# A change to a kernel

A Trainium2 kernel in raw Bass. Each change is traced through the code before it is run; then its result is given, and at the end why.

## The inputs

From the reference program:

~~~python
D_MODEL = 1024
BATCH = 1
SEQ = 256
DEPTH = 2
GRID_W = 64
CTX_LEN = 256
N_MIXERS = 3
N_MOD = 9
FFN_HIDDEN = 256 * ((8 * D_MODEL + 767) // 768)
FFN_RESIDUAL = 0.5
DN_HEAD_DIM = 128
DN_HEADS = D_MODEL // DN_HEAD_DIM
DN_CONV = 5
DN_CHUNK = 64
SWA_HEAD_DIM = 64
SWA_HEADS = D_MODEL // SWA_HEAD_DIM
SWA_KV_HEADS = SWA_HEADS // 4
WINDOW = 128
ATTN_BLOCK = 128
RET_HEADS = 4
RET_QK_DIM = D_MODEL // RET_HEADS
RET_V_DIM = 2 * RET_QK_DIM
RET_CHUNK = 128
ROPE_BASE = 10000.0
EPS = 1e-6
D_RNN = 1024
RNN_BLOCKS = 16
RNN_BLOCK = D_RNN // RNN_BLOCKS
CONV_WIDTH = 4
LRU_C = 8.0
N_HEADS = 16
QK_NOPE = 64
QK_ROPE = 32
V_HEAD = 64
Q_LORA = 384
KV_LORA = 256
ROPE_THETA = 10000.0
Q_BLOCK = 128
D_MIX = N_HEADS * V_HEAD
IN_WIDTH = 2 * D_RNN + Q_LORA + KV_LORA + QK_ROPE + 2 * D_MIX
D_FF = 3 * D_MODEL
FFN_CONV_WIDTH = 3
ALPHA = (2 * DEPTH) ** 0.25
BETA = (8 * DEPTH) ** -0.25
NEG_INF = -1e30
_drawn_inputs = setup_inputs
def setup_inputs(seed=0):
    out = dict(first_inputs(seed))
    for name, value in second_inputs(seed + 1).items():
        if name != "x":
            out[name + "_2"] = value
    return out
def setup_inputs(seed=0):
    import zlib
    import numpy as np
    out = dict(_drawn_inputs(seed))
    spreads = {}
    factors = {'norm_g': 6.241,
     'dn_o_gain': 8.0,
     'swa_q_gain': 8.0,
     'swa_k_gain': 8.0,
     'swa_sink': 8.0,
     'conv_b_2': 4.044,
     'gx_b_2': 8.0,
     'ga_b_2': 8.0,
     'q_norm_g_2': 8.0,
     'kv_norm_g_2': 8.0,
     'ffn_conv_b_2': 6.07}
    for name, (base, spread) in spreads.items():
        noise = np.random.default_rng([zlib.crc32(name.encode()), seed]).standard_normal(out[name].shape)
        drawn = base * np.exp(spread * noise) if base else spread * noise
        out[name] = __import__('jax').numpy.asarray(drawn.astype(out[name].dtype))
    for name, factor in factors.items():
        out[name] = (out[name] * factor).astype(out[name].dtype)
    return out
~~~

## The kernel

This version passes the check below. Parts that the changes do not touch are left out, as marked.

~~~python
from contextlib import ExitStack
import numpy as np
import concourse.bass as bass
from concourse import mybir
F32 = mybir.dt.float32
F32R = mybir.dt.float32r
I32 = mybir.dt.int32
ALU = mybir.AluOpType
ACT = mybir.ActivationFunctionType
AX = mybir.AxisListType
P = 128
D = 1024
DC = D // P
CTX = 256
SEQ = 256
T = CTX + SEQ
DEPTH = 2
RING = 4
# ... lines 19 to 27 left out
CK = 128
LEVELS = 7
QUAD = 4
SH, SKV, SD = 16, 4, 64
WINDOW = 128
RC, FC2, CW, FCW = 8, 24, 4, 3
# ... lines 34 to 37 left out
GELU_C = float(np.sqrt(2.0 / np.pi))
# ... lines 39 to 48 left out
for _l in range(DEPTH):
    STREAMS += [(f"mla_r{_l}", 4, 2048), (f"mla_in{_l}", 15, 2048), (f"rnn_gate{_l}", 1, 2048), (f"mla_uq{_l}", 4, 1152),
                (f"mla_uk{_l}", 1, 2048), (f"mla_uv{_l}", 1, 2048),
                (f"mla_out{_l}", 4, 2048), (f"up{_l}", 24, 2048), (f"down{_l}", 16, 1536)]
WHOLE = ("ada", "rnn_gate", "mla_uq", "mla_uk", "mla_uv")
BASE, SPLIT = {}, {}
_n = _m = 0
for _name, _slots, _w in STREAMS:
    BASE[_name] = _n
    _n += _slots
    if not _name.startswith(WHOLE):
# ... lines 60 to 65 stand in the diff
X_FIRST = 80
UNITS = 12
MOD_IN = {(0, 0): 0, (0, 1): 1, (2, 0): 2, (2, 1): 3, (3, 0): 4}
HEAD_UNITS = 8
PARAMS = [("ada_b", 288), ("norm_g", 96), ("dn_conv", 120), ("dn_a", 64), ("dn_dt", 64), ("dn_gain", 1),
          ("q_gain", 1), ("k_gain", 1), ("sink", 16), ("conv_w", 64), ("conv_b", 16), ("gx_b", 16), ("ga_b", 16),
          ("lam", 16), ("qn_g", 6), ("kvn_g", 4), ("ln1_g", 16), ("ln1_b", 16), ("ln2_g", 16), ("ln2_b", 16),
          ("fc_w", 288), ("fc_b", 96), ("cond", 16)]
POFF = {}
_n = 0
for _name, _w in PARAMS:
    POFF[_name] = _n
    _n += _w
NPARAM = _n
# ... lines 80 to 144 left out
def build(nc, A, out):
    es = ExitStack()
    with es:
        def sem(name):
            return es.enter_context(nc.semaphore(name))
# ... lines 150 to 160 left out
        ring = sb("ring", [P, RING, SLOT])
        big = sb("big", [P, 24 * T])
        core = sb("core", [P, 30 * 512])
        ring_lo = at_byte("ring_lo", [P, RING, SLOT], place["ring"], F32R)
        h_lo = at_byte("h_lo", [P, DC, T], place["h"], F32R)
        hid_r = at_byte("hid_r", [P, 24 * T], place["big"], F32R)
        h_hi = at_byte("h_hi", [P, DC, T], place["core"] + 4 * 7168, F32R)
        w_hi = at_byte("w_hi", [P, 2, SLOT], place["core"] + 4 * 11264, F32R)
        x_r = at_byte("x_r", [P, DC, T], place["x"], F32R)
        zbuf = sb("zbuf", [P, 8 * T])
        par = sb("par", [P, NPARAM])
# ... lines 172 to 178 left out
        psum = [es.enter_context(nc.psum_tensor(f"bank{i}", [P, BANK], F32)) for i in range(8)]
        OUT_BANK, STAT, MISC = 4, 6, 7
        def p_(name, a=0, n=None):
            o = POFF[name] + a
            return par[:, o:o + (PW[name] - a if n is None else n)]
# ... lines 184 to 194 left out
        hid2 = core[:, 3072:4096].rearrange("p (b t) -> p b t", b=2)
        std = core[:, 0:512]
        rstd = core[:, 512:1024]
        ada_pair = core[:, 4096:6144].rearrange("p (b f) -> p b f", b=4)
        ada_ev = core[:, 4096:4608].rearrange("p (b f) -> p b f", b=2)
        ada_w = zbuf[:, 0:2 * SLOT].rearrange("p (b f) -> p b f", b=2)
        tanh2 = core[:, 1024:2048].rearrange("p (b t) -> p b t", b=2)
        swu2 = core[:, 2048:3072].rearrange("p (b t) -> p b t", b=2)
        def late(name, a=0, n=None):
            o = LOFF[name] + a
            return zbuf[:, o:o + (LW[name] - a if n is None else n)]
        sqk = big[:, 0:10 * T].rearrange("p (c t) -> p c t", t=T)
        svt = big[:, 10 * T:12 * T].rearrange("p (c f) -> p c f", f=256)
        stage_q = core[:, 13312:13312 + 2 * 512].rearrange("p (b t) -> p b t", b=2)
        stage_v = core[:, 14336:14336 + 2 * 256].rearrange("p (b c f) -> p b c f", b=2, c=2)
        logit = core[:, 0:1024].rearrange("p (b t) -> p b t", b=2)
        expo = core[:, 1024:2048].rearrange("p (b t) -> p b t", b=2)
        probt = core[:, 2048:3072].rearrange("p (b t) -> p b t", b=2)
        small = core[:, 14848:14848 + 8 * 8].rearrange("p (n u) -> p n u", n=8)
# ... lines 214 to 221 left out
        mhid_hi, mhid_lo = by8(hid_r[:, 0:FC2 * SEQ]), by8(hid_r[:, FC2 * SEQ:2 * FC2 * SEQ])
        mq = by8(core[:, 3072:3072 + 4096])
        mk = by8(core[:, 7168:7168 + 4096])
        mtmp = core[:, 11264:13312]
        lat_sq = by8(core[:, 0:1280])
        lat_std = core[:, 1280:1792]
        lat_r = core[:, 1792:2304]
        rx, ra = core[:, 3072:5120], core[:, 5120:7168]
        rdec, re2, rth = core[:, 7168:9216], core[:, 9216:11264], core[:, 11264:13312]
        hlow, hhigh = h[:, :, 0:SEQ], h[:, :, SEQ:T]
# ... lines 232 to 240 stand in the diff
        ttmp = core[:, 4096:5120].rearrange("p (b t) -> p b t", b=2)
        sqh = core[:, 5120:5120 + 4 * 512].rearrange("p (b t) -> p b t", b=4)
        dstd = core[:, 7168:7168 + 8 * 512].rearrange("p (b t) -> p b t", b=8)
        grec = core[:, 11264:11264 + 4 * 512].rearrange("p (b t) -> p b t", b=4)
        TOK_G, TOK_BETA, TOK_GC, TOK_EGC, TOK_BEG, TOK_T1, TOK_T2, TOK_T3 = range(8)
        def tokv(n):
            return tok[:, n, :]
        QN = ["K", "V", "TG", "TB", "DT", "EG", "QD", "LT", "M0", "M1", "X", "XT", "Y", "KD", "S"]
        quad = [{q: core[:, (s * len(QN) + n) * 512:(s * len(QN) + n + 1) * 512].rearrange("p (h t) -> p h t", h=QUAD)
# ... lines 250 to 254 left out
        landed = [sem(f"landed{i}") for i in range(RING)]
# ... lines 256 to 259 left out
        slots_used = sem("slots_used")
# ... lines 261 to 315 left out
        uq_done = sem("uq_done")
        uk_done = sem("uk_done")
        uv_done = sem("uv_done")
        kb_done = sem("kb_done")
        merged = sem("merged")
        ln_mean = sem("ln_mean")
        ln_cent = sem("ln_cent")
        ln_sq = sem("ln_sq")
# ... lines 324 to 330 stand in the diff
        h2_done = sem("h2_done")
        dn = {}
        for nm in ("staged", "gr", "kq", "eg", "d", "dt", "dtm", "lt", "qg", "xt0", "mt", "xtr", "ttok", "x0", "toks",
                   "y", "yc", "z", "xu", "wt", "nw", "vmm", "vn", "end", "state"):
            dn[nm] = [sem(f"dn_{nm}{s}") for s in range(2)]
        class Steps:
            def __init__(self, eng, s):
                self.eng, self.s, self.n = eng, s, 0
            def __call__(self, ins):
                self.n += 1
                ins.then_inc(self.s, 1)
                self.eng.wait_ge(self.s, self.n)
            def mark(self, ins):
                self.n += 1
                ins.then_inc(self.s, 1)
                return self.n
            def until(self, n):
                self.eng.wait_ge(self.s, n)
            def reset(self):
                self.until(self.n)
                self.eng.sem_clear(self.s)
                self.n = 0
            def last(self, ins):
                self(ins)
                self.eng.sem_clear(self.s)
                self.n = 0
        def over_slots(eng, slots, body, apart=0):
            full = (slots - apart) // RING
            if full > 1:
                with eng.Fori(0, full) as i:
                    for u in range(RING):
                        body(i * RING + u, i, u)
                rest = range(full * RING, slots)
            else:
                rest = range(slots)
            for n in rest:
                body(n, n // RING, n % RING)
        def landed_slot(eng, name, i, u):
            k = BASE[name] + u
            eng.wait_ge(landed[k % RING], 16 * (i + (k // RING + 1)))
            return k % RING
        H_SPLITS = ["k0", "k1", "dn_out", "k2", "k3", "k4", "swa_out", "k5"] \
            + [f"{n}{l}" for l in range(DEPTH) for n in ("mla_in", "mla_out", "up")]
# ... lines 374 to 377 left out
        def high_part(name, u, a, b):
            k = (SPLIT[name] + u) % (4 if name.startswith(DEEP) else 2)
# ... lines 380 to 385 left out
        def pieces(name, u):
            w = WIDTH[name]
            whole = w // 256 * 256
            if (SPLIT[name] + u) % 4 < 2 or not name.startswith(DEEP) or whole == w:
# ... lines 390 to 393 left out
        def used(name, n):
            return BASE[name] + n + 1
        block = es.enter_context(nc.Block())
        @block.sync
        def _(sp):
            for name, slots, width in STREAMS:
                def load(n, i, u, name=name, width=width):
                    k = BASE[name] + u
                    if not (name == "ada" and isinstance(n, int) and n < RING):
                        sp.wait_ge(slots_used, n + (BASE[name] - RING + 1))
                    sp.dma_start(ring[:, k % RING, 0:width], A[name][n, :, :]).then_inc(landed[k % RING], 16)
                if name == "ada":
                    sp.dma_start(x[:, :, :], A["x_t"]).then_inc(x_in, 16)
                    for n in range(RING):
                        load(n, 0, n)
                    with sp.Fori(1, slots // RING) as i:
                        for u in range(RING):
                            load(i * RING + u, i, u)
                else:
                    over_slots(sp, slots, load)
# ... lines 414 to 417 left out
        def _(pe):
            def weights(eng, name, i, u):
# ... lines 420 to 422 left out
                eng.wait_ge(lo_done, i * RING + (k + 1))
# ... lines 424 to 445 left out
            def ada_head(n):
                w = weights(pe, "ada", n // RING, n % RING)
                bank = n // 2 if n < HEAD_UNITS else 4 + (n - HEAD_UNITS) // 2
                partials(psum[bank][:, (n % 2) * 256:(n % 2) * 256 + 256], w).then_inc(slots_used, 1)
# ... lines 450 to 455 left out
            def ada_part(m, h, b):
                pe.wait_ge(ada_landed[b], h * 16 + (16 * (UNITS // 2 * m) + 16))
                partials(psum[STAT][:, 0:256], ada_w[:, b, :]).then_inc(ada_mm, 1)
# ... lines 459 to 464 left out
            def ffn(f, k, t0):
                l, half = divmod(f, 2)
                for hf in range(2):
                    name = f"w1_{l}{half}{hf}"
                    def up(n, i, u, name=name, hf=hf):
# ... lines 470 to 479 left out
                        mm.then_inc(slots_used, 1)
# ... lines 481 to 490 left out
            def project_out(name, base, src, kc, parts, t0, s0=None, m=None, ready=None):
                s0 = t0 if s0 is None else s0
                s1 = s0 + T - t0
                def slot(n, i, u):
# ... lines 495 to 511 left out
                    mm.then_inc(slots_used, 1)
# ... lines 513 to 515 left out
            def delta_in(k):
                def slot(n, i, u):
                    w = weights(pe, "dn_in", i, u)
                    for q in range(2):
                        bank = (2 * u + q) % 4
# ... lines 521 to 525 left out
                    mm.then_inc(slots_used, 1)
# ... lines 527 to 532 left out
                mm.then_inc(slots_used, 1)
# ... lines 534 to 635 left out
            def window(k):
                for n in range(5):
# ... lines 638 to 647 left out
                    mm.then_inc(slots_used, 1)
# ... lines 649 to 654 left out
                mm.then_inc(slots_used, 1)
# ... lines 656 to 705 left out
            def block2(l):
                def rnn_in(n):
# ... lines 708 to 716 left out
                    mm.then_inc(slots_used, 1)
                for n in range(4):
                    rnn_in(n)
                def proj(n, i, u):
# ... lines 721 to 727 left out
                    mm.then_inc(slots_used, 1)
# ... lines 729 to 744 left out
                pe.matmul(psum[MISC][:, 0:1], ones, eps, start=True, stop=True).then_inc(slots_used, 1)
                pe.wait_ge(ml_n, l + 1)
                pe.wait_ge(rl_dve, 4 * (l + 1))
                for n in range(4):
# ... lines 749 to 758 left out
                    mm.then_inc(slots_used, 1)
# ... lines 760 to 768 left out
                pe.matmul(psum[MISC][:, 0:1], ones, eps, start=True, stop=True).then_inc(slots_used, 1)
# ... lines 770 to 777 left out
                pe.matmul(psum[MISC][:, 0:1], ones, eps, start=True, stop=True).then_inc(slots_used, 1)
# ... lines 779 to 796 left out
                def up(n, i, u):
                    w = weights(pe, f"up{l}", i, u)
                    pe.wait_ge(h2_done, n + (FC2 * l + 1))
                    for q in range(2):
                        for c in range(DC):
                            chunk_ready(f"up{l}", u == 0 and q == 0, c)
# ... lines 803 to 805 left out
                    mm.then_inc(slots_used, 1)
                over_slots(pe, FC2, up)
                project_out(f"down{l}", X_FIRST + 2 * DC * l + DC, (mhid_hi, mhid_lo), 12, 2, CTX, 0,
                            ready=(h2_done, 4 + FC2 * l))
                layer_norm(2 * l + 1)
            def mla_scores(i, u):
                b, e = u // 2, u % 2
                keys = lambda n: mk[0:96, bass.ds(i * 4 + u, 1), 0:n].rearrange("p a t -> p (a t)")
# ... lines 814 to 816 left out
            def mla_values(u):
                b, r = u // 2, u % 2
                dst = psum[4 + u % 2][64 * r:64 * r + 64, :]
                v = lambda c: stage_v[:, b, c, r * VH:(r + 1) * VH]
                pe.matmul(dst[:, 0:P], v(0), probt[:, u % 2, 0:P], start=True, stop=True)
                pe.matmul(dst[:, P:2 * P], v(0), probt[:, u % 2, P:2 * P], start=True, stop=False)
                pe.matmul(dst[:, P:2 * P], v(1), probt[:, u % 2, 2 * P:3 * P], start=False, stop=True).then_inc(at["o"], 1)
            def layer_norm(m):
                for c in range(DC):
                    pe.wait_ge(x_done, CREDIT + X_FIRST + DC * m + c + 1)
                    mm = pe.matmul(psum[STAT][:, 0:SEQ], ones, x[:, c, CTX:T], start=(c == 0), stop=(c == DC - 1))
                mm.then_inc(ln_mean, 1)
                for c in range(DC):
                    pe.wait_ge(ln_sq, DC * m + c + 1)
                    mm = pe.matmul(psum[STAT][:, SEQ:T], ones, hlow[:, c, :], start=(c == 0), stop=(c == DC - 1))
# ... lines 832 to 861 left out
        def _(act):
            act.dma_start(par[:, :], A["params"]).then_inc(params_in, 16)
            act.dma_start(con[:, 0:NFIRST], A["consts"][:, 0:NFIRST]).then_inc(consts_in, 16)
            act.wait_ge(params_in, 16)
            act.activation(ctmp[:, :, :], p_("cond").rearrange("p (c s) -> p c s", s=2), ACT.Tanh, scale=0.5)\
                .then_inc(act_step, 1)
            def high(name, n, i, u):
                r = landed_slot(act, name, i, u)
                act.wait_ge(slots_used, n + (BASE[name] - (3 if name.startswith(DEEP) else 1)))
                for a, b in pieces(name, u):
                    part = high_part(name, u, a, b)
# ... lines 873 to 889 stand in the diff
                if not (isinstance(g, int) and ada_count(m, g) < 2):
                    act.wait_ge(ada_mm, ada_count(m, g) - 1)
                act.dma_start(ada_w[:, b, :], A["ada_later"][g + UNITS * m, :, :]).then_inc(ada_landed[b], 16)
            def ada_take(m, g, b):
                act.wait_ge(ada_mm, ada_count(m, g) + 1)
                act.activation(ada_ev[:, b, :], psum[STAT][:, 0:256], ACT.Copy).then_inc(ada_out, 1)
            def pair_take(p):
                act.wait_ge(slots_used, 2 * p + 2)
                act.activation(ada_pair[:, p % 4, :], psum[p][:, :], ACT.Copy).then_inc(pair_out, 1)
            def norm(k, t0):
# ... lines 900 to 903 left out
                for c in range(DC):
                    act.activation(h[:, c, t0:T], x[:, c, t0:T], ACT.Square).then_inc(sq_done, 1)
# ... lines 906 to 909 left out
                act.activation(std[:, t0:T], psum[STAT][:, t0:T], ACT.Sqrt, scale=1.0 / D, bias=eps).then_inc(std_done, 1)
                if t0 == 0:
                    act.wait_ge(mod_done, k + 1)
                    for c in range(DC):
                        act.wait_ge(xn_done, DC * k + c + 1)
                        act.activation(h[:, c, 0:CTX], h[:, c, 0:CTX], ACT.Identity, scale=amp[:, k, 2 * c:2 * c + 1],
                                       bias=mod[:, k, 0, 2 * c:2 * c + 1]).then_inc(h0_done, 1)
            def ffn(f, k, t0, after):
                l, half = divmod(f, 2)
                for hf in range(2):
                    def slot(n, i, u, hf=hf):
                        if m is not None and not isinstance(n, int):
                            ada_take(m, n, u % 2)
                            load_ada(m, n + 2, u % 2)
                        act.wait_ge(slots_used, n + used(f"w1_{l}{half}{hf}", 0))
                        act.activation(tanh2[:, u % 2, t0:T], psum[u % 2][:, t0:T], ACT.Tanh, scale=0.5).then_inc(tanh_done, 1)
                    def out_slot(n, i, u):
                        if m is not None and n % 2 == 0:
# ... lines 928 to 934 left out
                    stream(f"w1_{l}{half}{hf}", f"w2_{l}{half}{hf}", slot)
                    stream(f"w2_{l}{half}{hf}", f"w1_{l}{half}1" if hf == 0 else after, out_slot)
            def window(k):
                def take(n, i, u):
                    for m in (2 * n, 2 * n + 1):
                        t0 = CTX if m < 8 else 0
                        act.wait_ge(slots_used, used("swa_qk", n))
                        act.activation(sqk[:, m, t0:T], psum[m % 4][:, t0:T], ACT.Copy).then_inc(sw_done, 1)
                for n in range(5):
                    if n < 4:
                        high("swa_qk", n + 1, (n + 1) // RING, (n + 1) % RING)
                    else:
                        high("swa_v", 0, 0, 0)
                    take(n, 0, 0)
                act.wait_ge(slots_used, used("swa_v", 0))
                for tc in range(4):
                    act.activation(svt[:, tc, :], psum[(tc + 2) % 4][:, 0:256], ACT.Copy).then_inc(sw_done, 1)
                for c in range(10):
# ... lines 953 to 956 left out
                    act.activation(sqh[:, c % 4, t0:T], sqk[:, c, t0:T], ACT.Square).then_inc(hs_done, 1)
# ... lines 958 to 964 left out
                high("swa_out", 0, 0, 0)
                stream("swa_out")
                act.wait_ge(slots_used, BASE["w1_110"])
                first_highs("w1_110")
            def window_exp(kvp, i, u):
                j, r = u // 2 % 2, u % 2
                sink = par[:, bass.ds(i * 2 + (POFF["sink"] + 4 * (2 * kvp + r) + u // 4), 1)]
                act.activation(expo[:, u % 2, :], logit[:, u % 2, :], ACT.Exp, bias=small[:, 1, u:u + 1],
                               accum_out=small[:, 2, u:u + 1])
                act.activation(small[:, 3, u:u + 1], sink, ACT.Exp, bias=small[:, 1, u:u + 1]).then_inc(at["e"], 1)
            def attend_act(units, at_unit, exps, width):
                for t in range(units + 1):
# ... lines 977 to 979 left out
                    if t >= 1:
                        u = t - 1
                        act.wait_ge(at["t"], at_unit(u + 1))
                        act.activation(probt[:, u % 2, 0:width], psum[2 + u % 2][:, 0:width], ACT.Copy).then_inc(at["tc"], 1)
# ... lines 984 to 992 left out
            def block2(l):
                if l == 0:
                    act.sem_inc(pj_done, 4)
                def proj(n, i, u):
                    for q in range(2):
                        if q == 0:
                            act.wait_ge(slots_used, n + used(f"mla_in{l}", 0))
                        m = 2 * n + q
                        src = psum[(2 * u + q) % 4][:, 0:SEQ]
                        if m < 8:
                            act.activation(gelu_in[:, m * SEQ:(m + 1) * SEQ], src, ACT.Copy).then_inc(pj_done, 1)
                        elif m < 13:
                            act.activation(lat[:, m - 8, :], src, ACT.Copy).then_inc(pj_done, 1)
                        elif m < 29:
                            act.activation(gate_a_b[:, (m - 13) * SEQ:(m - 12) * SEQ], src, ACT.Tanh, scale=0.5).then_inc(pj_done, 1)
                        else:
# ... lines 1009 to 1017 stand in the diff
                act.activation(lat_std[:, 0:SEQ], psum[STAT][:, 0:SEQ], ACT.Sqrt, scale=1.0 / (QL * P), bias=eps)
                act.activation(lat_std[:, SEQ:T], psum[STAT][:, SEQ:T], ACT.Sqrt, scale=1.0 / (KVL * P), bias=eps)\
                    .then_inc(ml_std, 1)
                for c in range(RC):
                    act.wait_ge(rg_done, RC * l + c + 1)
                    act.activation(rx[:, c * SEQ:(c + 1) * SEQ], psum[c % 4][:, 0:SEQ], ACT.Tanh, scale=0.5,
                                   bias=p_("gx_b", RC * l + c, 1))
                    act.activation(ra[:, c * SEQ:(c + 1) * SEQ], psum[c % 4][:, SEQ:T], ACT.Tanh, scale=0.5,
                                   bias=p_("ga_b", RC * l + c, 1)).then_inc(rt_done, 1)
                act.wait_ge(rl_dve, 4 * l + 1)
                act.activation(rdec, ra, ACT.Exp)
                act.activation(re2, ra, ACT.Exp, scale=2.0)
                act.activation(rth, ra, ACT.Tanh).then_inc(rl_act, 1)
                act.wait_ge(rl_dve, 4 * l + 2)
                act.activation(re2, re2, ACT.Sqrt, scale=-1.0).then_inc(rl_act, 1)
                act.activation(rth, gelu_in, ACT.Square).then_inc(rl_act, 1)
                act.wait_ge(rl_dve, 4 * l + 3)
                act.activation(rth, rth, ACT.Tanh, scale=GELU_C).then_inc(rl_act, 1)
                for m in range(20):
                    if m < 8:
                        act.wait_ge(slots_used, used(f"mla_uq{l}", m // 2))
                        act.activation(mq[0:96, 2 * m:2 * m + 2, :].rearrange("p c t -> p (c t)"), psum[m % 4][0:96, :], ACT.Copy)\
                            .then_inc(uq_done, 1)
                    elif m < 16:
                        c = m - 8
                        act.wait_ge(uk_done, 8 * l + c + 1)
                        act.activation(mk[0:64, 2 * c:2 * c + 2, :].rearrange("p c t -> p (c t)"), psum[m % 4][0:64, :], ACT.Copy)\
                            .then_inc(uq_done, 1)
                    else:
                        c = m - 16
                        act.wait_ge(uv_done, 4 * l + c + 1)
                        act.activation(vtok[:, c // 2, (c % 2) * 512:(c % 2) * 512 + 512], psum[m % 4][:, :], ACT.Copy)\
                            .then_inc(uq_done, 1)
                with act.Fori(0, 4) as i:
                    attend_act(4, lambda U: U + i * 4 + (32 + 16 * l), mla_exp, 384)
                act.wait_ge(at["od"], CREDIT + 32 + 16 * (l + 1))
# ... lines 1054 to 1065 stand in the diff
                act.activation(expo[:, u % 2, 0:P], logit[:, u % 2, 0:P], ACT.Exp, bias=small[:, 2, u:u + 1],
                               accum_out=small[:, 4, u:u + 1])
                act.activation(expo[:, u % 2, P:3 * P], logit[:, u % 2, P:3 * P], ACT.Exp, bias=small[:, 3, u:u + 1],
                               accum_out=small[:, 5, u:u + 1]).then_inc(at["e"], 1)
            def layer_norm(m):
                for c in range(DC):
                    act.wait_ge(ln_cent, DC * m + c + 1)
                    act.activation(hlow[:, c, :], hhigh[:, c, :], ACT.Square).then_inc(ln_sq, 1)
                act.wait_ge(ln_var, m + 1)
                act.activation(ln_std, psum[STAT][:, SEQ:T], ACT.Sqrt, scale=1.0 / D, bias=eps).then_inc(ln_root, 1)
            def delta(k):
                mine = Steps(act, act_step)
                mine.n = act_steps[0]
                def proj(n, i, u):
                    for q in range(2):
                        act.wait_ge(conv_done, 2 * n + (q + 1))
                        act.activation(ttmp[:, q, :], conv2[:, q, :], ACT.Tanh).then_inc(pr_tanh, 1)
                high("dn_in", 1, 0, 1)
                stream("dn_in", "dn_ab", proj, ahead=2)
                for c in range(16):
                    if c >= 4:
                        act.wait_ge(hsum_done, c - 3)
                    if c == 0:
                        act.wait_ge(pr_free, 4 + 32)
                        act.wait_ge(slots_used, used("dn_ab", 0))
                    act.activation(sqh[:, c % 4, :], qkv[:, c, :], ACT.Square).then_inc(hs_done, 1)
# ... lines 1092 to 1095 left out
                mine(act.activation(tokv(TOK_T2), tokv(TOK_T2), ACT.Exp, scale=-1.0))
                mine(act.activation(p_("dn_a"), p_("dn_a"), ACT.Exp))
                act.activation(tokv(TOK_T2), tokv(TOK_T2), ACT.Ln, bias=ones[:, 0:1]).then_inc(gate_act, 1)
                act.activation(tokv(TOK_BETA), tokv(TOK_BETA), ACT.Tanh, scale=0.5).then_inc(gate_act, 1)
                act.wait_ge(gate_pe, 1)
                act.activation(tokv(TOK_EGC), psum[MISC][:, 0:64], ACT.Exp).then_inc(gate_act, 1)
# ... lines 1102 to 1105 left out
                for c in range(DNH):
# ... lines 1107 to 1111 left out
                    act.activation(sqh[:, c % 4, :], h[:, c, :], ACT.Square).then_inc(hs_done, 1)
# ... lines 1113 to 1117 left out
                high("dn_out", 0, 0, 0)
                stream("dn_out", "w1_010")
            act_steps = [1]
            def roots(c, base, count, scale, bank, t0=0):
# ... lines 1122 to 1124 left out
                act.activation(dstd[:, c % 8, t0:T], psum[bank + c % 2][:, t0:T], ACT.Sqrt, scale=scale, bias=eps)\
                    .then_inc(hstd_done, 1)
            def delta_unit_act(hg, cp, cc):
# ... lines 1128 to 1136 left out
                for s in range(2):
                    q, b = quad[s], dbank[s]
                    act.wait_ge(dn["xtr"][s], U + 1)
                    act.activation(q["X"], b[0], ACT.Copy).then_inc(dn["x0"][s], 1)
                for n in range(1, LEVELS):
                    for s in range(2):
                        q, b = quad[s], dbank[s]
                        act.wait_ge(dn["y"][s], U * (LEVELS - 1) + n)
                        act.activation(q["Y"][:, :, seen(s, n)], b[0][:, :, seen(s, n)], ACT.Copy).then_inc(dn["yc"][s], 1)
                for s in range(2):
                    q, b = quad[s], dbank[s]
                    act.wait_ge(dn["wt"][s], U + 1)
                    act.activation(q["Y"], b[0], ACT.Copy, scale=-1.0).then_inc(dn["nw"][s], 1)
                for s in range(2):
                    q, b = quad[s], dbank[s]
                    act.wait_ge(dn["vmm"][s], U + 1)
                    act.activation(q["X"], b[1], ACT.Copy).then_inc(dn["vn"][s], 1)
# ... lines 1154 to 1175 left out
        def _(dve):
            step = Steps(dve, dve_step)
            turn = Steps(dve, dve_turn)
# ... lines 1179 to 1181 left out
            dve.sem_inc(h2_done, 4)
# ... lines 1183 to 1228 left out
            def add_out(name, k, per_chunk, gate, t0):
                for c in range(DC):
                    slot = c if per_chunk == 0 else c // 2
                    dve.wait_ge(slots_used, used(name, slot))
                    for s in range(0 if t0 == 0 else 1, 2):
                        xs = x[:, c, s * CTX:(s + 1) * CTX]
                        ins = dve.scalar_tensor_tensor(xs, psum[OUT_BANK + c % 2][:, s * CTX:(s + 1) * CTX],
                                                       gate[:, 2 * c + s:2 * c + s + 1], xs, ALU.mult, ALU.add)
                    ins.then_inc(x_done, 1)
            def ffn(f, k, t0):
                l, half = divmod(f, 2)
                for hf in range(2):
                    def slot(n, i, u, hf=hf):
# ... lines 1242 to 1246 left out
                        one = lambda v: v[:, bass.ds(n, 1), t0:T].rearrange("p a t -> p (a t)")
# ... lines 1248 to 1311 left out
            def window_take(kvp, i, u):
                b, j, r = u // 4, u // 2 % 2, u % 2
                dst = h[64 * r:64 * r + 64, bass.ds(i * 2 + (kvp * 4 + b), 1), CTX + j * P:CTX + (j + 1) * P]
                dve.tensor_copy(dst.rearrange("p a t -> p (a t)"), psum[4 + u % 2][64 * r:64 * r + 64, 0:P]).then_inc(at["od"], 1)
# ... lines 1316 to 1354 left out
            def block2(l):
                if l == 0:
                    dve.wait_ge(x_done, CREDIT + X_FIRST)
                split_x(f"mla_in{l}")
                cw = lambda c, tap: p_("conv_w", (RC * l + c) * CW + tap, 1)
                for c in range(RC):
                    if c % 2 == 0:
                        dve.wait_ge(slots_used, used(f"mla_r{l}", c // 2))
                    src, dst = psum[c % 4], xc[:, c, :]
                    step(dve.tensor_scalar(dst, src[:, 0:SEQ], cw(c, 3), p_("conv_b", RC * l + c, 1), ALU.mult, ALU.add))
                    for tap in (0, 1, 2):
                        o = 3 - tap
                        ins = dve.scalar_tensor_tensor(dst[:, o:SEQ], src[:, 0:SEQ - o], cw(c, tap), dst[:, o:SEQ],
                                                       ALU.mult, ALU.add)
                        if tap < 2:
                            step(ins)
                        else:
                            ins.then_inc(xc_done, 1)
                dve.wait_ge(ml_std, l + 1)
                step(dve.reciprocal(lat_r, lat_std))
                for c in range(QL + KVL):
                    g = p_("qn_g", QL * l + c, 1) if c < QL else p_("kvn_g", KVL * l + c - QL, 1)
                    r = lat_r[:, 0:SEQ] if c < QL else lat_r[:, SEQ:T]
                    ins = dve.scalar_tensor_tensor(lat[:, c, :], lat[:, c, :], g, r, ALU.mult, ALU.mult)
                ins.then_inc(ml_n, 1)
                for c in range(RC):
# ... lines 1381 to 1383 left out
                    ins = dve.tensor_scalar(seg, seg, n, n, ALU.mult, ALU.add)
                ins.then_inc(rl_dve, 1)
# ... lines 1386 to 1414 left out
                with dve.Fori(0, 4) as i:
                    attend_dve(4, lambda U: U + i * 4 + (32 + 16 * l), mla_logits, mla_norm, lambda u: mla_take(i, u, l))
                dve.wait_ge(at["od"], CREDIT + 32 + 16 * (l + 1))
                step(dve.tensor_scalar(gate_a, gate_a, 0.25, None, ALU.mult))
                dve.scalar_tensor_tensor(hhigh, hhigh, 0.5, by8(gate_a), ALU.mult, ALU.add).then_inc(merged, 1)
                dve.wait_ge(merged, l + 1)
                for c in range(DC):
                    split(f"mla_out{l}", c, hhigh[:, c, :], CTX)
# ... lines 1423 to 1457 stand in the diff
                if H_SPLITS.index(name) > H_SPLITS.index("mla_in0"):
                    dve.wait_ge(ln_done, 2 * int(name[-1]) + (1 if name[:2] == "up" else 0))
                for c in range(DC):
                    split(name, c, x[:, c, CTX:T], CTX)
            def mla_logits(u):
                turn(dve.scalar_tensor_tensor(logit[:, u % 2, 0:384], psum[u % 2][:, 0:384], (NOPE + ROPE) ** -0.5, late("m_mask"),
                                              ALU.mult, ALU.add))
                dve.reduce_max(small[:, 0, u:u + 1], logit[:, u % 2, 0:P], AX.X)
                turn(dve.reduce_max(small[:, 1, u:u + 1], logit[:, u % 2, P:3 * P], AX.X))
                dve.tensor_scalar(small[:, 2:4, u:u + 1], small[:, 0:2, u:u + 1], -1.0, None, ALU.mult).then_inc(at["m"], 1)
            def mla_norm(u):
                (turn.last if u == 3 else turn)(dve.reciprocal(small[:, 6:8, u:u + 1], small[:, 4:6, u:u + 1]))
# ... lines 1470 to 1472 left out
            def mla_take(i, u, l):
                r = u % 2
                dst = h[64 * r:64 * r + 64, bass.ds(i * 2 + u // 2, 1), CTX:T].rearrange("p a t -> p (a t)")
                g = gate_b[64 * r:64 * r + 64, bass.ds(i * (2 * SEQ) + (u // 2) * SEQ, SEQ)]
                dve.scalar_tensor_tensor(dst, g, 1.0, psum[4 + u % 2][64 * r:64 * r + 64, 0:SEQ], ALU.add, ALU.mult)\
                    .then_inc(at["od"], 1)
            def add_scaled(name, per_chunk, k):
                for c in range(DC):
                    dve.wait_ge(slots_used, used(name, 2 * c + 1 if per_chunk == 2 else c // 2))
                    xs = x[:, c, CTX:T]
                    dve.scalar_tensor_tensor(xs, xs, ALPHA, psum[OUT_BANK + c % 2][:, CTX:T], ALU.mult, ALU.add).then_inc(x_done, 1)
            def layer_norm(m, name, l):
                dve.wait_ge(ln_mean, m + 1)
                step(dve.tensor_scalar(ln_mu, psum[STAT][:, 0:SEQ], 1.0 / D, None, ALU.mult))
                for c in range(DC):
                    dve.tensor_tensor(hhigh[:, c, :], x[:, c, CTX:T], ln_mu, ALU.subtract).then_inc(ln_cent, 1)
                dve.wait_ge(ln_root, m + 1)
                step(dve.reciprocal(ln_r, ln_std))
                for c in range(DC):
                    ins = dve.scalar_tensor_tensor(x[:, c, CTX:T], hhigh[:, c, :], p_(name + "_g", DC * l + c, 1), ln_r, ALU.mult, ALU.mult)
                step(ins)
                for c in range(DC):
                    ins = dve.tensor_scalar(x[:, c, CTX:T], x[:, c, CTX:T], p_(name + "_b", DC * l + c, 1), None, ALU.add)
                ins.then_inc(ln_done, 1)
            def delta(k):
                halves = lambda ap: ap.rearrange("p (s t) -> p s t", s=2)
                step(dve.tensor_scalar(p_("dn_conv"), p_("dn_conv"), 0.5, None, ALU.mult))
                def taps(n, i, u):
                    for q in range(2):
                        bank = (2 * u + q) % 4
                        src, dst = halves(psum[bank][:, :]), halves(conv2[:, q, :])
                        if q == 0:
                            dve.wait_ge(slots_used, n + used("dn_in", 0))
                        dve.wait_ge(pr_free, 2 * n + (q + 3))
                        w = lambda tap: par[:, bass.ds(n * (2 * CONV) + (POFF["dn_conv"] + q * CONV + tap), 1)]
                        turn(dve.tensor_scalar(dst, src, w(2), None, ALU.mult))
                        for tap, o in ((0, -2), (1, -1), (3, 1), (4, 2)):
                            a0, a1 = max(0, -o), CTX - max(0, o)
                            ins = dve.scalar_tensor_tensor(dst[:, :, a0:a1], src[:, :, a0 + o:a1 + o], w(tap),
                                                           dst[:, :, a0:a1], ALU.mult, ALU.add)
                            if tap < 4:
                                (turn.last if (q, tap) == (1, 3) else turn)(ins)
                            else:
                                ins.then_inc(conv_done, 1)
                        dve.wait_ge(conv_done, 2 * n + (q + 1))
                    for q in range(2):
                        dve.wait_ge(pr_tanh, 2 * n + (q + 1))
                        dve.scalar_tensor_tensor(big[:, bass.ds(n * (2 * T) + q * T, T)], ttmp[:, q, :], 1.0, conv2[:, q, :],
                                                 ALU.add, ALU.mult).then_inc(pr_free, 1)
                def gate(n, i, u):
                    for q in range(2):
                        c = 2 * n + q - 24
                        if q == 0:
                            dve.wait_ge(slots_used, used("dn_in", n))
# ... lines 1527 to 1533 left out
                over_slots(dve, 12, taps)
                for n in range(12, 16):
                    gate(n, n // 4, n % 4)
                dve.wait_ge(slots_used, used("dn_ab", 0))
                ab = psum[MISC][:, 0:128].rearrange("p (c d g h) -> p d g c h", c=4, d=2, g=2)
                by = lambda n: tokv(n).rearrange("p (d c h) -> p d c h", d=2, c=4)
                for d in range(2):
                    step(dve.tensor_copy(by(TOK_BETA)[:, d], ab[:, d, 1]))
                    step(dve.tensor_tensor(by(TOK_T1)[:, d], ab[:, d, 0], p_("dn_dt").rearrange("p (d c h) -> p d c h", d=2, c=4)[:, d], ALU.add))
# ... lines 1543 to 1546 left out
                dve.scalar_tensor_tensor(tokv(TOK_G), tokv(TOK_T3), -1.0, p_("dn_a"), ALU.mult, ALU.mult).then_inc(gates_done, 1)
# ... lines 1548 to 1575 left out
            def delta_unit_dve(hg, cp, cc):
# ... lines 1577 to 1609 left out
                for s in range(2):
# ... lines 1611 to 1613 left out
                    dst = h[:, bass.ds(hg * QUAD, QUAD), bass.ds(tcs[s] * CK, CK)]
# ... lines 1615 to 1619 left out
                    (turn.last if s == 1 else turn)(dve.tensor_tensor(q["S"], q["S"], q["EG"][:, :, edge:edge + 1].broadcast_to([P, QUAD, CK]), ALU.mult))
                    dve.tensor_tensor(q["S"], q["S"], b[3], ALU.add).then_inc(dn["state"][s], 1)
# ... lines 1622 to 1639 left out
        def _(pool):
            psteps = Steps(pool, pool_turn)
            def low(*names):
                for name in names:
                    def slot(n, i, u, name=name):
                        pool.wait_ge(hi_done, n + (SPLIT[name] + 1))
                        r = (BASE[name] + u) % RING
                        for a0, b0 in pieces(name, u):
                            for a in range(a0, b0, LOW_COLS):
                                b = min(b0, a + LOW_COLS)
                                part = high_part(name, u, a, b)
                                ins = pool.tensor_tensor(like(ring_lo[:, r, a:b], part), like(ring[:, r, a:b], part),
                                                         part.bitcast(F32), ALU.subtract)
                        ins.then_inc(lo_done, 1)
# ... lines 1654 to 1701 left out
            def attend_pool(l):
# ... lines 1703 to 1709 left out
                else:
                    with pool.Fori(0, 4) as i:
                        for b in range(2):
                            pool.wait_ge(at["o"], i * 4 + (2 * b - 2 + 32 + 16 * l))
                            pool.tensor_copy(stage_q[0:96, b, :], mq[0:96, bass.ds(i * 4 + 2 * b, 2), :].rearrange("p a t -> p (a t)"))
                            pool.tensor_copy(stage_v[:, b, :, :], vtok[:, :, bass.ds(i * 256 + b * 128, 128)]).then_inc(at["q"], 1)
# ... lines 1716 to 1743 left out
def layout(i):
# ... lines 1745 to 1750 left out
    conv = lambda w: np.moveaxis(w.reshape(w.shape[:-1] + (-1, P)), -1, 0).swapaxes(-1, -2).reshape(P, -1)
# ... lines 1752 to 1823 left out
~~~

## The check

Each version is built for the chip and then run in the instruction-level simulator with its race detector on. The run must end, and the outputs must be finite and agree with the reference within bounds. A version can fail by a data race, a semaphore race, a deadlock, NaN or inf, wrong values, a read of memory that it has not written, or a refusal by the build. The simulator fills memory that was never written with NaN and refuses most reads of bytes that still belong to an earlier tile. The race detector takes semaphore waits and drains, with what follows from them, as order. Queue order serves between TensorE's matmuls and transposes, except in the row-tile case below; on another engine it does not order a compute instruction's write after an earlier compute instruction's read, whatever the distance. It also counts as data races, when nothing orders them, two engines on one PSUM bank and 32-partition quadrant, reads included; two matmuls from different row tiles of one tiling mode into one bank and quadrant; and two Pool instructions in which different Q7 cores both read or both write the same 16 partitions, the cores being counted from each operand's start partition. A wait on an engine's compute instruction covers its earlier compute instructions. Most reads of SBUF or PSUM bytes last written under another tensor's name are refused, padding included.

## Change 1, to the kernel above

~~~diff
--- before.py
+++ after.py
@@ -60,6 +60,7 @@
         SPLIT[_name] = _m
         _m += _slots
 DEEP = ("w1_11", "w2_11", "mla_", "up", "down")
+DEEP_AHEAD = 3
 WIDTH = {n: w for n, _, w in STREAMS}
 COUNT = {n: c for n, c, _ in STREAMS}
 X_BEFORE = [0, 16, 24, 40, 56, 64]
@@ -232,9 +233,9 @@
         ln_mu, ln_std, ln_r = core[:, 4096:4352], core[:, 0:256], core[:, 256:512]
         conv_g = core[:, 512:1024].rearrange("p (b t) -> p b t", b=2)
         conv_v = core[:, 1024:1536].rearrange("p (b t) -> p b t", b=2)
-        gsq = core[:, 1536:2048].rearrange("p (b t) -> p b t", b=2)
+        gsq = psum[STAT][:, :].rearrange("p (b t) -> p b t", b=2)
         gpoly = core[:, 2048:2560].rearrange("p (b t) -> p b t", b=2)
-        gtanh = core[:, 2560:3072].rearrange("p (b t) -> p b t", b=2)
+        gtanh = [psum[MISC][:, 0:SEQ], psum[OUT_BANK + 1][:, 0:SEQ]]
         qkv = big[:, 0:24 * T].rearrange("p (c t) -> p c t", t=T)
         zs = zbuf[:, :].rearrange("p (c t) -> p c t", t=T)
         conv2 = core[:, 3072:4096].rearrange("p (b t) -> p b t", b=2)
@@ -324,7 +325,10 @@
         ln_var = sem("ln_var")
         ln_root = sem("ln_root")
         ln_done = sem("ln_done")
+        cc_done = sem("cc_done")
         cg_done = sem("cg_done")
+        hid2_done = sem("hid2_done")
+        hc_done = sem("hc_done")
         gs_done = sem("gs_done")
         gp_done = sem("gp_done")
         gt_done = sem("gt_done")
@@ -873,17 +877,20 @@
                     ins = act.activation(part, like(ring[:, r, a:b], part), ACT.Copy)
                 ins.then_inc(hi_done, 1)
             def first_highs(name):
-                for n in range(2 if name.startswith(DEEP) else 1):
+                for n in range(DEEP_AHEAD if name.startswith(DEEP) else 1):
                     high(name, n, 0, n)
             def stream(name, after=None, body=None, ahead=None):
-                ahead = ahead or (2 if name.startswith(DEEP) else 1)
+                deep = name.startswith(DEEP)
+                ahead = ahead or (DEEP_AHEAD if deep else 1)
                 def slot(n, i, u):
+                    if body is not None and deep:
+                        body(n, i, u)
                     if isinstance(n, int) and n + ahead >= COUNT[name]:
                         if after is not None and n + ahead - COUNT[name] < COUNT[after]:
                             high(after, n + ahead - COUNT[name], 0, n + ahead - COUNT[name])
                     else:
                         high(name, n + ahead, i + (u + ahead) // RING, (u + ahead) % RING)
-                    if body is not None:
+                    if body is not None and not deep:
                         body(n, i, u)
                 over_slots(act, COUNT[name], slot, apart=ahead)
             def load_ada(m, g, b):
@@ -1009,9 +1016,9 @@
                             act.activation(kpe[64:96, :], src[64:96, :], ACT.Copy).then_inc(pj_done, 1)
                 stream(f"mla_r{l}", f"mla_in{l}")
                 for n in range(15):
-                    if n < 13:
-                        high(f"mla_in{l}", n + 2, (n + 2) // RING, (n + 2) % RING)
                     proj(n, n // RING, n % RING)
+                    if n < 15 - DEEP_AHEAD:
+                        high(f"mla_in{l}", n + DEEP_AHEAD, (n + DEEP_AHEAD) // RING, (n + DEEP_AHEAD) % RING)
                 act.wait_ge(pj_done, 4 + 30 * (l + 1))
                 act.activation(core[:, 0:1280], big[:, 8192:9472], ACT.Square).then_inc(ml_sq, 1)
                 act.wait_ge(ml_sum, l + 1)
@@ -1054,12 +1061,30 @@
                 first_highs(f"mla_out{l}")
                 stream(f"mla_out{l}", f"up{l}")
                 layer_norm(2 * l)
-                def gel(n, i, u):
-                    act.wait_ge(cg_done, n + (FC2 * l + 1))
-                    act.activation(gsq[:, u % 2, :], conv_g[:, u % 2, :], ACT.Square).then_inc(gs_done, 1)
-                    act.wait_ge(gp_done, n + (FC2 * l + 1))
-                    act.activation(gtanh[:, u % 2, :], gpoly[:, u % 2, :], ACT.Tanh, scale=GELU_C).then_inc(gt_done, 1)
-                stream(f"up{l}", f"down{l}", gel)
+                def centre(n):
+                    act.wait_ge(slots_used, used(f"up{l}", n))
+                    bank, b = psum[n % 4], n % 2
+                    for dst, src, c in ((conv_g, bank[:, 0:SEQ], n + 48 * l), (conv_v, bank[:, SEQ:T], n + 48 * l + 24)):
+                        ins = act.activation(dst[:, b, :], src, ACT.Identity, scale=p_("fc_w", c * FCW + 2, 1), bias=p_("fc_b", c, 1))
+                    ins.then_inc(cc_done, 1)
+                def cast(n):
+                    act.wait_ge(hid2_done, FC2 * l + n + 1)
+                    act.activation(mhid_hi[:, n, :], gtanh[n % 2], ACT.Copy).then_inc(hc_done, 1)
+                for n in range(FC2):
+                    b = n % 2
+                    centre(n)
+                    ahead = n + DEEP_AHEAD
+                    if ahead < FC2:
+                        high(f"up{l}", ahead, ahead // RING, ahead % RING)
+                    else:
+                        high(f"down{l}", ahead - FC2, 0, ahead - FC2)
+                    act.wait_ge(cg_done, FC2 * l + n + 1)
+                    act.activation(gsq[:, b, :], conv_g[:, b, :], ACT.Square).then_inc(gs_done, 1)
+                    if n >= 1:
+                        cast(n - 1)
+                    act.wait_ge(gp_done, FC2 * l + n + 1)
+                    act.activation(gtanh[b], gpoly[:, b, :], ACT.Tanh, scale=GELU_C * 0.044715).then_inc(gt_done, 1)
+                cast(FC2 - 1)
                 stream(f"down{l}", f"mla_r{l + 1}" if l < DEPTH - 1 else None)
                 layer_norm(2 * l + 1)
             def mla_exp(u):
@@ -1423,35 +1448,43 @@
                 add_scaled(f"mla_out{l}", 1, 6 + 2 * l)
                 layer_norm(2 * l, "ln1", l)
                 split_x(f"up{l}")
-                def conv(dst, src, c):
-                    w = lambda tap: par[:, bass.ds(c * FCW + (POFF["fc_w"] + tap), 1)]
-                    turn(dve.tensor_scalar(dst, src, w(2), par[:, bass.ds(c + POFF["fc_b"], 1)], ALU.mult, ALU.add))
-                    turn(dve.scalar_tensor_tensor(dst[:, 1:SEQ], src[:, 0:SEQ - 1], w(1), dst[:, 1:SEQ], ALU.mult, ALU.add))
-                    return dve.scalar_tensor_tensor(dst[:, 2:SEQ], src[:, 0:SEQ - 2], w(0), dst[:, 2:SEQ], ALU.mult, ALU.add)
-                def gel(n, i, u):
-                    b = u % 2
-                    bank = psum[u % 4]
-                    dve.wait_ge(slots_used, n + used(f"up{l}", 0))
-                    dve.wait_ge(h2_done, n + (FC2 * l + 3))
-                    conv(conv_g[:, b, :], bank[:, 0:SEQ], n + 48 * l).then_inc(cg_done, 1)
-                    turn(conv(conv_v[:, b, :], bank[:, SEQ:T], n + (48 * l + 24)))
-                    if u > 0:
-                        finish(n - 1, u - 1)
-                    dve.wait_ge(gs_done, n + (FC2 * l + 1))
-                    turn(dve.tensor_scalar(gpoly[:, b, :], gsq[:, b, :], 0.044715, 1.0, ALU.mult, ALU.add))
-                    dve.tensor_tensor(gpoly[:, b, :], gpoly[:, b, :], conv_g[:, b, :], ALU.mult).then_inc(gp_done, 1)
-                    if u == RING - 1:
-                        finish(n, u)
-                def finish(n, u):
-                    b = u % 2
-                    dve.wait_ge(gt_done, n + (FC2 * l + 1))
-                    turn(dve.scalar_tensor_tensor(conv_g[:, b, :], gtanh[:, b, :], 1.0, conv_g[:, b, :], ALU.add, ALU.mult))
-                    turn(dve.scalar_tensor_tensor(hid2[:, b, 0:SEQ], conv_g[:, b, :], 0.5, conv_v[:, b, :], ALU.mult, ALU.mult))
-                    one = lambda v: v[:, bass.ds(n, 1), :].rearrange("p a t -> p (a t)")
-                    (turn.last if u == RING - 1 else turn)(dve.tensor_copy(one(mhid_hi), hid2[:, b, 0:SEQ]))
-                    dve.tensor_tensor(one(mhid_lo), hid2[:, b, 0:SEQ], one(mhid_hi).bitcast(F32), ALU.subtract)\
+                def taps(n):
+                    b, bank = n % 2, psum[n % 4]
+                    g, v, raw_g, raw_v = conv_g[:, b, :], conv_v[:, b, :], bank[:, 0:SEQ], bank[:, SEQ:T]
+                    wg = lambda tap: p_("fc_w", (n + 48 * l) * FCW + tap, 1)
+                    wv = lambda tap: p_("fc_w", (n + 48 * l + 24) * FCW + tap, 1)
+                    dve.wait_ge(cc_done, FC2 * l + n + 1)
+                    g1 = turn.mark(dve.scalar_tensor_tensor(g[:, 1:SEQ], raw_g[:, 0:SEQ - 1], wg(1), g[:, 1:SEQ], ALU.mult, ALU.add))
+                    v1 = turn.mark(dve.scalar_tensor_tensor(v[:, 1:SEQ], raw_v[:, 0:SEQ - 1], wv(1), v[:, 1:SEQ], ALU.mult, ALU.add))
+                    turn.until(g1)
+                    dve.scalar_tensor_tensor(g[:, 2:SEQ], raw_g[:, 0:SEQ - 2], wg(0), g[:, 2:SEQ], ALU.mult, ALU.add)\
+                        .then_inc(cg_done, 1)
+                    turn.until(v1)
+                    return turn.mark(dve.scalar_tensor_tensor(v[:, 2:SEQ], raw_v[:, 0:SEQ - 2], wv(0), v[:, 2:SEQ],
+                                                              ALU.mult, ALU.add))
+                def gated(n):
+                    b = n % 2
+                    dve.wait_ge(gt_done, FC2 * l + n + 1)
+                    turn(dve.scalar_tensor_tensor(gtanh[b], gtanh[b], 1.0, conv_g[:, b, :], ALU.add, ALU.mult))
+                    dve.scalar_tensor_tensor(gtanh[b], gtanh[b], 0.5, conv_v[:, b, :], ALU.mult, ALU.mult)\
+                        .then_inc(hid2_done, 1)
+                def rest(n):
+                    dve.wait_ge(hc_done, FC2 * l + n + 1)
+                    dve.tensor_tensor(mhid_lo[:, n, :], gtanh[n % 2], mhid_hi[:, n, :].bitcast(F32), ALU.subtract)\
                         .then_inc(h2_done, 1)
-                over_slots(dve, FC2, gel)
+                for n in range(FC2):
+                    b = n % 2
+                    taps(n)
+                    if n >= 1:
+                        gated(n - 1)
+                    dve.wait_ge(gs_done, FC2 * l + n + 1)
+                    dve.scalar_tensor_tensor(gpoly[:, b, :], gsq[:, b, :], 1.0 / 0.044715, conv_g[:, b, :], ALU.add, ALU.mult)\
+                        .then_inc(gp_done, 1)
+                    if n >= 1:
+                        rest(n - 1)
+                gated(FC2 - 1)
+                rest(FC2 - 1)
+                turn.reset()
                 add_scaled(f"down{l}", 2, 7 + 2 * l)
                 layer_norm(2 * l + 1, "ln2", l)
             def split_x(name):
~~~

### Trace

1. Hunks in order.
- `DEEP_AHEAD = 3` is a new constant.
- `gsq` moves from core 1536:2048 to bank 6 (STAT). `gtanh` moves to bank 7 (MISC) 0:256 and bank 5 0:256.
- New semaphores: `cc_done`, `hid2_done`, `hc_done`.
- `first_highs` and `stream`: three highs ahead for deep names, body before the high.
- `mla_in` loop: `proj` first, then the high of n+3.
- ACT `gel` becomes an unrolled loop with `centre` and `cast`, touching banks 0..3, 5, 6, 7, conv_g, conv_v and mhid_hi.
- DVE `gel` becomes `taps`, `gated`, `rest`, then `turn.reset()`.

2. Does three-ahead overwrite a live high part? `high` waits `slots_used >= n + (BASE[name] - 3)` for deep names, so slot n's high starts once slot n-4 is used. High parts cycle modulo 4 by `high_part`. For up, n=0 issues high 3 with a wait of BASE, met before `centre(0)` returns. n=20 issues high 23 with a wait of BASE+20. n=21..23 issue down 0..2, down 0 waiting BASE[down]-3, that is up slots 0..20 used. Each wait is at most what `centre(n)` already established.

3. Can the ring starve it? SP loads global slot k after `slots_used >= k-3`, so up slot n+3 loads once n-1 is used. Of ACT's highs, PE's slot n needs only high n, issued three trips earlier. No cycle arises.

4. Loop bounds. w1_11 has 11 slots: with apart=3, (11-3)//4 = 2, loop 0..7 and the rest 8..10, the same split as apart=2 and as PE's 11//4. The `isinstance` test for `ada_take` therefore covers the same trips. down: 13//4 = 3, loop 0..11, highs to 14; n=12 gives 15; n=13..15 give mla_r1 0..2. mla_r: n=0 gives 3, n=1..3 give mla_in 0..2. mla_in: n<12 gives highs 3..14. Every high is issued exactly once and in order.

5. Does the third early high land on live bytes? For mla_out it follows the wait on `at["od"]` for all units, so mk, mtmp and stage_q are finished. For w1_110 it follows `slots_used >= BASE["w1_110"]`. Parts 0 and 1 are plausibly `w_hi`, core 11264:15360, which layer_norm avoids. The placement of the other two is in left-out lines; nothing printed shows a clash.

6. `centre(n)` on ACT waits `used(up, n)`, reads `psum[n % 4]`, writes conv_g and conv_v of parity n%2. Could gated(n-2) on DVE still read them? ACT's preceding trip ran `cast(n-2)`, which waits `hid2_done >= n-1` within the layer, raised by the last read in gated(n-2). Square(n-2), ACT's own reader, passes through gs_done, DVE's gpoly, then ACT's wait on `gp_done`. So the write is ordered after both readers.

7. Banks 0..3. DVE `taps(n)` reads bank n%4 after `cc_done`, so ACT's reads are over; ACT's next `centre` uses bank (n+1)%4. PE's slot n waits `h2_done >= n + FC2*l + 1`. With the initial 4, that means rest(n-4) is complete, hence taps(n-4) and centre(n-4). At n=3 the value 4 suffices at once; n=4 needs rest(0), which runs in DVE trip 1; n=23 needs rest(19), in trip 20. No collision or hang follows.

8. DVE chain in `taps`. g1 and v1 are marked; `turn.until(g1)` precedes the second g tap, `until(v1)` the second v tap. The last v tap is marked without a wait. gated(n-1)'s `turn(...)` waits the cumulative count, which includes that mark; for n=0, taps(1)'s `until(g1)` covers it. gpoly(n) reads conv_g after `gs_done`, which follows cg_done. Each read after write has a wait.

9. Bank 6. Square(n) writes gsq, gpoly(n) reads after `gs_done`, ACT waits `gp_done` before the next trip's square. ACT and DVE thus never overlap there. The layer-norm readers of STAT precede the x splits that PE needed before up slot 0. The later PE write waits on x_done from `add_scaled`, after every gpoly.

10. Banks 7 and 5. Tanh(n) writes gtanh[b], gated(n) rewrites in place after `gt_done`, cast(n) reads after `hid2_done`, rest(n) reads after `hc_done`. The risk is tanh(n+2) against rest(n): ACT waits gp_done(n+2), and gpoly(n+2) comes after rest(n) in DVE order, so that wait covers it. Tanh(n+1) against gated(n) or rest(n) uses the other bank. For n=23, bank 5: down's c=1 is the first PE write there if slots run as `2 * c + 1` in `add_scaled` implies, after c=0 has needed all 24 chunks through `ready=(h2_done, 4 + FC2 * l)`.

11. Operands. Each new DVE instruction has one PSUM tensor input: gsq with conv_g, gtanh with conv_g or conv_v, gtanh with mhid_hi. The Trainium skill's PSUM page permits one, and permits 4-byte VectorE and ScalarE writes; all these are fp32. mhid_hi is written by ACT and read back through the same `hid_r` tensor.

12. Progress per trip: ACT does centre(n), square(n), cast(n-1), tanh(n); DVE does taps(n), gated(n-1), gpoly(n), rest(n-1). cast(n-1) needs gated(n-1), which needs the previous tanh; tanh(n) needs gpoly(n), which needs square(n); rest(n-1) needs the cast already issued. The tails gated(23), cast(23), rest(23) match. Counts continue at 24*l.

13. Arithmetic. (g² + 1/0.044715)·g scaled by GELU_C·0.044715 equals GELU_C·(g + 0.044715 g³). `centre` gives tap 2 plus bias with indices n+48l and n+48l+24, as the removed code did. (t+1)·g·0.5·v is unchanged.

14. `turn.reset()` waits for 24·4 − 1 = 95 increments (72 marks from taps, 23 in-loop gated) plus the final gated, 96 in all, then clears; only DVE uses it.

15. The riskiest new access is tanh(n+2) overwriting the bank that rest(n) reads, closed by `act.wait_ge(gp_done, FC2 * l + n + 1)`. What remains open is the hidden placement of the third high part. The forecast is a pass.

Verdict before the run: it passes the check (chance of passing: 82 in 100).

### Result

The version passed the check. It also gave the right result on a Trainium2 chip.

## Why change 1 passed

A near version failed with a data race:

~~~text
PsumBankConflict: PSUM bank conflict (core 0): DVE READ(bank7) and the earlier Activation WRITE(bank7) both use PSUM bank 7, partitions 0-31, and nothing orders them: the earlier instruction is Activation instruction #1067 and engine DVE is only synchronized with Activation instructions through #1066.
Prior Instruction I-14482 : ACT Activation wait:S[gp_done]>=2 out=[dt.float32@bank7_set+256:[[512, 128], [1, 256]]] in=[dt.float32@core_53_set+2304:[[15360, 128], [1, 256]], 0, 0.035677408136300125, 0] func=ActivationFunctionType.Tanh  update:S[gt_done]++1
[cut]
~~~

From that version to this one:

~~~diff
--- before.py
+++ after.py
@@ -236,5 +236,5 @@
         gsq = psum[STAT][:, :].rearrange("p (b t) -> p b t", b=2)
         gpoly = core[:, 2048:2560].rearrange("p (b t) -> p b t", b=2)
-        gtanh = psum[MISC][:, :].rearrange("p (b t) -> p b t", b=2)
+        gtanh = [psum[MISC][:, 0:SEQ], psum[OUT_BANK + 1][:, 0:SEQ]]
         qkv = big[:, 0:24 * T].rearrange("p (c t) -> p c t", t=T)
         zs = zbuf[:, :].rearrange("p (c t) -> p c t", t=T)
@@ -1070,5 +1070,5 @@
                 def cast(n):
                     act.wait_ge(hid2_done, FC2 * l + n + 1)
-                    act.activation(mhid_hi[:, n, :], gtanh[:, n % 2, :], ACT.Copy).then_inc(hc_done, 1)
+                    act.activation(mhid_hi[:, n, :], gtanh[n % 2], ACT.Copy).then_inc(hc_done, 1)
                 for n in range(FC2):
                     b = n % 2
@@ -1084,5 +1084,5 @@
                         cast(n - 1)
                     act.wait_ge(gp_done, FC2 * l + n + 1)
-                    act.activation(gtanh[:, b, :], gpoly[:, b, :], ACT.Tanh, scale=GELU_C * 0.044715).then_inc(gt_done, 1)
+                    act.activation(gtanh[b], gpoly[:, b, :], ACT.Tanh, scale=GELU_C * 0.044715).then_inc(gt_done, 1)
                 cast(FC2 - 1)
                 stream(f"down{l}", f"mla_r{l + 1}" if l < DEPTH - 1 else None)
@@ -1466,10 +1466,10 @@
                     b = n % 2
                     dve.wait_ge(gt_done, FC2 * l + n + 1)
-                    turn(dve.scalar_tensor_tensor(gtanh[:, b, :], gtanh[:, b, :], 1.0, conv_g[:, b, :], ALU.add, ALU.mult))
-                    dve.scalar_tensor_tensor(gtanh[:, b, :], gtanh[:, b, :], 0.5, conv_v[:, b, :], ALU.mult, ALU.mult)\
+                    turn(dve.scalar_tensor_tensor(gtanh[b], gtanh[b], 1.0, conv_g[:, b, :], ALU.add, ALU.mult))
+                    dve.scalar_tensor_tensor(gtanh[b], gtanh[b], 0.5, conv_v[:, b, :], ALU.mult, ALU.mult)\
                         .then_inc(hid2_done, 1)
                 def rest(n):
                     dve.wait_ge(hc_done, FC2 * l + n + 1)
-                    dve.tensor_tensor(mhid_lo[:, n, :], gtanh[:, n % 2, :], mhid_hi[:, n, :].bitcast(F32), ALU.subtract)\
+                    dve.tensor_tensor(mhid_lo[:, n, :], gtanh[n % 2], mhid_hi[:, n, :].bitcast(F32), ALU.subtract)\
                         .then_inc(h2_done, 1)
                 for n in range(FC2):
~~~

The easiest place to break is the overlap of adjacent units: ACT's tanh(n+1) against DVE's `rest(n)`. DVE runs `taps(n)`, `gated(n - 1)`, the `gpoly` write, then `rest(n - 1)`. ACT's tanh(n) waits only `gp_done`, which DVE raises before `rest(n - 1)`. Nothing therefore orders tanh(1) and `rest(0)`.

The near version kept both parities in bank 7, `psum[MISC][:, :]` split in two. Its message shows the tanh with `gp_done>=2` writing bank 7 at +256, the unit 1 half, as ACT #1067. DVE is known only through #1066, likely `cast(0)`, which `hc_done` covers. The DVE read is not printed; it is likely `rest(0)` at columns 0 to 255. Different columns do not help: by the Trainium skill's PSUM page and the message, two engines on one bank and 32-partition quadrant conflict.

Here `gtanh = [psum[MISC][:, 0:SEQ], psum[OUT_BANK + 1][:, 0:SEQ]]` puts unit 0 in bank 7 and unit 1 in bank 5, so that unordered pair shares no bank. Reuse comes two units later: tanh(n+2) waits `gp_done` of n+2, raised after `rest(n)` in DVE order. `gsq` may keep both halves in bank 6, because square(n) follows ACT's `gp_done` wait of the preceding trip.

The trace in hindsight. The forecast was right. Step 10 decided it: "Tanh(n+1) against gated(n) or rest(n) uses the other bank" is what separates this version from the failing one, although step 15 named the tanh(n+2) pair as the riskiest access. Recounted: `turn` reaches 72 + 24 = 96, and PE's slot n needs `rest(n - 4)`.

Steps 2 and 5 rested on the left-out body of `high_part`, step 4 on an unprinted count of 11 for w1_11, and step 10 on an unprinted slot order in `project_out`. The pass settles for the simulator that the third early high part and the first write of bank 5 by `down` do no harm. The chip run separately gave the right result.

To carry over. When double-buffered scratch moves from SBUF to PSUM and two engines work on adjacent units without order between them, check that the two buffers lie in different banks, not merely in different columns of one bank.
